# A change to a kernel

A Trainium2 kernel in raw Bass. Each change is traced through the code before it is run; then its result is given, and at the end why.

## The inputs

From the reference program:

~~~python
D_MODEL = 1024
BATCH = 1
SEQ = 1024
DEPTH = 1
DEC_BATCH = 8
DEC_SEQ = 16
PAST_LEN = 256
CHUNK = 64
EPS = 1e-6
SSM_HEADS = 32
SSM_HEADDIM = 64
D_INNER = SSM_HEADS * SSM_HEADDIM
D_STATE = 128
SSM_GROUPS = 8
HEADS_PER_GROUP = SSM_HEADS // SSM_GROUPS
CONV_W = 4
CONV_DIM = D_INNER + 2 * SSM_GROUPS * D_STATE
GROUP_NORM_DIM = D_INNER // SSM_GROUPS
N_HEADS = 16
N_KV = 4
HEAD_DIM = 64
Q_PER_KV = N_HEADS // N_KV
WINDOW = 128
WIN_CHUNKS = WINDOW // CHUNK
ATTN_DIM = N_HEADS * HEAD_DIM
KV_DIM = N_KV * HEAD_DIM
ATTN_SCALE = HEAD_DIM ** -0.5
PEER_HEADS = 8
N_KEYS = 128
N_EXPERTS = N_KEYS * N_KEYS
PEER_TOPK = 16
D_KEY = 256
D_HALF = D_KEY // 2
PEER_BLOCK = 256
OFF_XBC = D_INNER
OFF_DT = OFF_XBC + CONV_DIM
OFF_Q = OFF_DT + SSM_HEADS
OFF_K = OFF_Q + ATTN_DIM
OFF_V = OFF_K + KV_DIM
OFF_GATE = OFF_V + KV_DIM
IN_DIM = OFF_GATE + 2 * D_MODEL
kernel_name = "hybrid_ssd_swa_peer_stream_step"
~~~

The reference program's inputs, by name, type and shape:

~~~text
x_prompt: float32 [1, 1024, 1024]
x_sample: float32 [8, 16, 1024]
cache_attn_k: float32 [1, 8, 128, 4, 64]
cache_attn_v: float32 [1, 8, 128, 4, 64]
state_conv: float32 [1, 8, 3, 4096]
state_ssm: float32 [1, 8, 32, 64, 128]
c_prompt: float32 [1, 1024]
c_sample: float32 [8, 1024]
ada_w: float32 [1, 1024, 6144]
ada_b: float32 [1, 6144]
norm1_g: float32 [1, 1024]
w_in: float32 [1, 1024, 9760]
conv_w: float32 [1, 4, 4096]
conv_b: float32 [1, 4096]
dt_bias: float32 [1, 32]
a_log: float32 [1, 32]
d_skip: float32 [1, 32]
ssm_norm_g: float32 [1, 2048]
attn_sinks: float32 [1, 16]
w_branch_ssm: float32 [1, 2048, 1024]
w_branch_attn: float32 [1, 1024, 1024]
w_out: float32 [1, 1024, 1024]
norm2_g: float32 [1, 1024]
peer_wq: float32 [1, 1024, 2048]
peer_keys: float32 [1, 8, 2, 128, 128]
peer_u: float32 [1, 16384, 1024]
peer_v: float32 [1, 16384, 1024]
final_g: float32 [1024]
~~~

## The kernel

This version passes the check below. Parts that the changes do not touch are left out, as marked.

~~~python
import concourse.bass as bass
from concourse import mybir
from contextlib import ExitStack
P = 128
D = 1024
KD = D // P
SEQ = 1024
NB, TS = 8, 16
T = SEQ + NB * TS
NT = T // P
HALF = P // 2
NC_ = 1 + NB
# ... lines 13 to 23 left out
H, HD, N = 32, 64, 128
G, R = 8, 4
INNER, CONV = H * HD, H * HD + 2 * G * N
TAPS = 4
NKV, QH, DH = 4, 4, 64
# ... lines 29 to 43 left out
ds = bass.ds
START = 1
# ... lines 46 to 49 left out
class Steps:
    def __init__(self, eng, sem, per_turn=0, turn=0, before=0):
        self.eng, self.sem, self.per_turn, self.turn = eng, sem, per_turn, turn
        self.before = self.n = before
    def step(self, ins):
        ins.then_inc(self.sem, 1)
# ... lines 56 to 58 left out
    def link(self, ins):
        self.step(ins)
        self.wait()
    def close(self):
        assert self.n - self.before == self.per_turn, (self.n - self.before, self.per_turn)
def open_(nc, ctx):
# ... lines 65 to 74 left out
    def sem(name, n=None, at=START):
        got = [nc.alloc_semaphore(name if n is None else f"{name}{i}") for i in range(n or 1)]
# ... lines 77 to 81 left out
        return got[0] if n is None else got
# ... lines 83 to 86 left out
def finish_modulation(nc, dve, per, raw, first, end, added):
    mod, n = per["mod"], end - first
    nc.vector.tensor_tensor(mod[:, first:end], raw, per["ada_b"][:, first:end].unsqueeze(2).to_broadcast([P, n, NC_]), ALU.add).then_inc(added, 1)
    dve.wait_ge(added, 1 + START)
    for which, at in ((0, KD), (1, 4 * KD)):
        if first <= at < end:
            nc.vector.scalar_tensor_tensor(out=per["gain"][:, which], in0=mod[:, at:at + KD], scalar=1.0,
                                           in1=per["norm_g"][:, which].unsqueeze(2).to_broadcast([P, KD, NC_]), op0=ALU.add, op1=ALU.mult)
def per_token(v, k):
    return v[:, k, 1:NC_].unsqueeze(2).to_broadcast([P, NB, TS])
def samples(x):
    return x[:, SEQ:T].rearrange("p (b t) -> p b t", t=TS)
def phase_front(nc, io, per, hi, lo, w_first, w_first2, ps):
# ... lines 100 to 102 left out
    with ExitStack() as ctx:
# ... lines 104 to 113 left out
        squared, added, summed, rooted, rec_r, spread_r = (sem("fr_" + n) for n in ("squared", "added", "summed", "rooted", "rec", "spread"))
# ... lines 115 to 209 left out
        def _(dve):
            v, ch = nc.vector, Steps(dve, chain)
            for k in range(1, KD):
                dve.wait_ge(squared, k + 1 + START)
                dve.wait_ge(added, k - 1 + START)
                v.tensor_tensor(total[:], total[:], sq[:, k % 2], ALU.add).then_inc(added, 1)
# ... lines 216 to 222 left out
            v.tensor_tensor(mod[:, 0:M], turned_ps[:, 0:M * NC_].rearrange("p (m c) -> p m c", c=NC_), bias[:, 0:M].unsqueeze(2).to_broadcast([P, M, NC_]), ALU.add).then_inc(mod_r, 1)
            dve.wait_ge(mod_r, 1 + START)
            v.scalar_tensor_tensor(out=gain[:, 0], in0=mod[:, KD:M], scalar=1.0, in1=g1[:, 0].unsqueeze(2).to_broadcast([P, KD, NC_]), op0=ALU.add, op1=ALU.mult).then_inc(mod_r, 1)
            dve.wait_ge(mod_r, 2 + START)
            dve.wait_ge(normed, KD + START)
            def move(k):
# ... lines 229 to 232 left out
                v.tensor_tensor(samples(out[:, b]), samples(out[:, b]), per_token(mod[:, 0:KD], k), ALU.add).then_inc(moved, 1)
# ... lines 234 to 260 left out
def phase_projection(nc, io, per, h, scr, vec, w, w2, ps):
# ... lines 262 to 266 left out
    PADP, PADS = TAPS - 1 + SEQ, TAPS - 1 + TS
    with ExitStack() as ctx:
# ... lines 269 to 386 left out
        def _(act):
# ... lines 388 to 412 left out
            def take_raw(i, s, more):
# ... lines 414 to 417 left out
                nc.scalar.copy(raw[:, s, PADP:].rearrange("p (b t) -> p b t", t=PADS)[:, :, TAPS - 1:],
                               ps[:, s, 2, SEQ - 2 * CW:CW].rearrange("p (b t) -> p b t", t=TS)).then_inc(evac[s], 1)
# ... lines 420 to 442 left out
        def _(dve):
# ... lines 444 to 453 left out
            ch.link(v.tensor_tensor(raw_dt[:], vd[:, :, KV:KV + H], rows[:, 0].unsqueeze(1).to_broadcast([P, NT, H]), ALU.add))
# ... lines 455 to 457 left out
            ch.link(v.scalar_tensor_tensor(out=dt[:], in0=raw_dt[:], scalar=0.0, in1=t2[:], op0=ALU.max, op1=ALU.add))
            ch.link(v.tensor_tensor(na[:], dt[:], rate[:].unsqueeze(1).to_broadcast([P, NT, H]), ALU.mult))
# ... lines 460 to 477 left out
            for n, x in ((0, a_[:]), (1, pv[:, 0, 0:NT * H].rearrange("p (t h) -> p t h", t=NT)), (2, dt[:])):
                v.tensor_copy(vec[:, :, n].rearrange("p g t r -> p t g r"), by_group(x))
            def decays_to_end():
                dve.wait_ge(dc_end, 1 + START)
                v.tensor_tensor(vec[:, :, 3].rearrange("p g t r -> p t g r"), by_group(toend[:]), by_group(dt[:]), ALU.mult)
            def convolve(i, more):
                ch = Steps(dve, chains, 12, i, before=1)
                for s in range(2):
# ... lines 486 to 493 left out
                    views = ((rp, lambda j: rp[:, j:j + SEQ], lambda a: a[:, s, 0:SEQ]),
                             (rs, lambda j: rs[:, :, j:j + TS], lambda a: samples(a[:, s])))
                    bufs = (acc, acc2, acc, acc2)
                    for j in range(TAPS):
                        for _, src, dst in views:
                            if j == 0:
                                ins = nc.vector.tensor_scalar(dst(bufs[0]), src(0), cwt[:, s, 0:1], cwt[:, s, TAPS:TAPS + 1], ALU.mult, ALU.add)
                            else:
                                ins = nc.vector.scalar_tensor_tensor(out=dst(bufs[j]), in0=src(j), scalar=cwt[:, s, j:j + 1], in1=dst(bufs[j - 1]), op0=ALU.mult, op1=ALU.add)
                        if j < TAPS - 1:
                            ch.link(ins)
                        else:
                            ins.then_inc(conv_ready[s], 1)
                    ch.step(nc.vector.tensor_copy(tail_p[:, ds(m, 1)].rearrange("p m t -> p (m t)"), rp[:, SEQ:PADP]))
                    nc.vector.tensor_copy(tail_s[:, ds(m, 1)].rearrange("p m (b t) -> p (m b) t", t=TAPS - 1), rs[:, :, TS:PADS]).then_inc(tail_done[s], 1)
# ... lines 509 to 514 left out
def ssd_groups(nc, io, per, scr, vec, h):
    LAST = NT - 1
    CH = 18
    W = R * HD
# ... lines 519 to 521 left out
    PAIRS = NB // 2
    with ExitStack() as ctx:
        sb, pb, sem = open_(nc, ctx)
        xT, bT, cT, zT = sb("sd_xT", [P, 2, 2, T]), sb("sd_bT", [P, 2, T]), sb("sd_cT", [P, 2, T]), sb("sd_zT", [P, 2, T])
        h0 = sb("sd_h0", [P, NB, W])
        hp = sb("sd_h", [P, W])
        vg = sb("sd_vec", [P, 2, 4, NT, R])
        skip, gain = sb("sd_skip", [P, G, 2]), sb("sd_gain", [P, G, 2])
        sg = sb("sd_skip_gain", [P, 2, 2, 2])
# ... lines 531 to 533 left out
        seg, ea, cts = (sb("sd_" + n, [P, 2, R, P]) for n in ("seg", "ea", "cts"))
        dec = mt = seg
        xe_own, bk_own, ea_own = sb("sd_xe_own", [P, W]), sb("sd_bk_own", [P, N]), sb("sd_ea_own", [P, NB, R])
# ... lines 537 to 539 left out
        psY = pb("sd_psY", [P, 2, 512])
# ... lines 541 to 546 left out
        x_in, z_in, h_in = sem("sd_in", 2), sem("sd_z_in"), sem("sd_h_in")
        small = sem("sd_small")
        vg_ready = sem("sd_vg", 2)
        tr, cum = sem("sd_tr", 2), sem("sd_cum", 2)
        xdt_r, bk_r, seg_r, ea_r, dec_r, mt_r, cts_r = (sem("sd_" + n, 2) for n in ("xdtr", "bkr", "segr", "ear", "decr", "mtr", "ctsr"))
        y_r, s_r, y_read, h_done = (sem("sd_" + n, 2) for n in ("yr", "sr", "yread", "hdone"))
        bkb_r, state_mm, state_mul, state_r = (sem("sd_" + n) for n in ("bkbr", "statemm", "statemul", "stater"))
        sq_r, sum_r, var_r, root_r, rec_r, spread_r, used_r = (sem("sd_" + n) for n in ("sqr", "sumr", "varr", "rootr", "recr", "spreadr", "usedr"))
        y_out, y_st, hs_st, hp_st = sem("sd_yout", 2), sem("sd_yst", 2), sem("sd_hsst"), sem("sd_hpst")
        yg_r = sem("sd_yg")
        chain = sem("sd_chain")
        block = begin(nc, ctx)
        ident, ones = per["const"][:, C_ID:C_ID + P], per["const"][:, C_ONE:C_ONE + P]
        tri = [per["const"][:, C_TRI + n * P:C_TRI + (n + 1) * P] for n in range(2)]
        neg = [per["const"][:, C_NEG + n * P:C_NEG + (n + 1) * P] for n in range(2)]
        def chunk(i, s, c):
            k = s * NT + c
            return k % 2, i * (CH // 2) + k // 2, int(c == LAST), slice(c * P, (c + 1) * P)
        def previous(i, s, c):
            k = s * NT + c - 1
            return k % 2, i * (CH // 2) + k // 2 + 1
# ... lines 568 to 576 stand in the diff
            with eng.Fori(1, G // 2 - 1) as i:
                group(i, 0, (i - 1, 1), (i, 1))
                group(i, 1, (i, 0), (i + 1, 0))
            group(G // 2 - 1, 0, (G // 2 - 2, 1), (G // 2 - 1, 1))
            group(G // 2 - 1, 1, (G // 2 - 1, 0), None)
        def after_step(i, s, c, nxt):
            return (i, s, c + 1) if c < LAST else (nxt + (0,) if nxt else None)
        @block.sync
        def _(sp):
            tile_of = lambda src, m: src[ds(m, 1)].rearrange("m p t -> p (m t)")
            def load_x(i, s):
                g = i * 2 + s
                for j in range(2):
                    sp.dma_start(xT[:, s, j], tile_of(scr["xbc"], g * 2 + j)).then_inc(x_in[s], 16)
                sp.dma_start(bT[:, s], tile_of(scr["xbc"], g + INNER // P)).then_inc(x_in[s], 16)
                sp.dma_start(cT[:, s], tile_of(scr["xbc"], g + (INNER // P + G))).then_inc(x_in[s], 16)
            def load_gate(i, s, j):
                sp.dma_start(fw[:], io["w_main"][ds((i * 2 + s) * 2 + (TG + j), 1)].rearrange("m p k c -> p (m k) c")).then_inc(fw_in, 16)
            def group(i, s, before, nxt):
                g = i * 2 + s
                sp.wait_ge(fw_lo[0], g + 1 + START)
                load_gate(i, s, 1)
                if nxt:
                    if before:
                        sp.wait_ge(yg_r, g + START)
                    load_x(*nxt)
                    sp.wait_ge(fw_lo[1], g + 1 + START)
                    load_gate(*nxt, 0)
                if before:
# ... lines 606 to 608 left out
                if before:
# ... lines 610 to 617 left out
        def _(pe):
            mm = nc.tensor.matmul
            def prepare(i, s, c):
                q, u, ms, at = chunk(i, s, c)
                if c == 0:
                    pe.wait_ge(x_in[s], i * 64 + 64 + START)
                    pe.wait_ge(vg_ready[s], i + 1 + START)
# ... lines 625 to 627 left out
                for j in range(2):
                    nc.tensor.transpose(psT[:, q, j * P:(j + 1) * P], xT[:, s, j, at], ident)
# ... lines 630 to 633 left out
                pe.wait_ge(ea_r[pq], n + START)
                for r in range(R):
                    last = mm(psA[:, r * P:(r + 1) * P], vg[:, s, 0, c, r:r + 1].to_broadcast([P, P]), tri[ms], start=True, stop=True)
# ... lines 637 to 648 left out
            def scan(i, s, c):
# ... lines 650 to 653 left out
                pe.wait_ge(y_read[q], u + START)
                pe.wait_ge(h_done[q], u + START)
                if c == LAST:
                    pe.wait_ge(h_in, i * 32 + (s + 1) * 16 + START)
                elif c > 0:
                    pq, n = previous(i, s, c)
                    pe.wait_ge(h_done[pq], n + START)
                for r in range(R):
                    o = psY[HD * (r % 2):HD * (r % 2) + HD, q, (r // 2) * P:(r // 2 + 1) * P]
                    if c == LAST:
                        for b in range(NB):
                            t = slice(b * TS, (b + 1) * TS)
                            mm(o[:, t], h0[:, b, r * HD:(r + 1) * HD], cts[:, q, r, t], start=(b == 0), stop=False, skip_group_check=True)
                    elif c > 0:
                        mm(o, hp[:, r * HD:(r + 1) * HD], cts[:, q, r], start=True, stop=False)
                    last = mm(o, xdt[:, q, r * HD:(r + 1) * HD], mt[:, q, r], start=(c == 0), stop=True, skip_group_check=(c == LAST))
                last.then_inc(y_r[q], 1)
                if c < LAST:
                    pe.wait_ge(bk_r[q], u + 1 + START)
                    mm(psY[:, q, 256:512], bk[:, q], xe[:, q], start=True, stop=True).then_inc(s_r[q], 1)
                else:
                    pe.sem_inc(s_r[q], 1)
            def states(i, s, p):
                g, n = i * 2 + s, (i * 2 + s) * PAIRS + p
                pe.wait_ge(bkb_r, n + 1 + START)
                if p < 2:
                    pe.wait_ge(used_r, g * NV + START)
                else:
                    pe.wait_ge(state_r, n - 1 + START)
                for e in range(2):
                    last = mm(psR[:, p % 2, e * W:(e + 1) * W], bkb[:, p % 2, e], xe_own[:], start=True, stop=True)
                last.then_inc(state_mm, 1)
            def variances(i, s):
                g = i * 2 + s
                pe.wait_ge(sum_r, g + 1 + START)
                pe.wait_ge(state_r, (g + 1) * PAIRS + START)
                for c in range(NT):
                    last = mm(psR[:, 0, c:c + 1], sq[:, 0, c * P:(c + 1) * P], ones[:, 0:1], start=True, stop=True)
                last.then_inc(var_r, 1)
            def spread(i, s, first, end):
                g = i * 2 + s
                pe.wait_ge(rec_r, g + 1 + START)
                for n in range(first, end):
                    a, w = COLS[n]
                    if n >= 2:
                        pe.wait_ge(used_r, g * NV + n - 1 + START)
                    for t in range(w // P):
                        last = mm(psR[:, n % 2, t * P:(t + 1) * P], rs[:, a // P + t:a // P + t + 1].to_broadcast([P, P]), ident, start=True, stop=True)
                    last.then_inc(spread_r, 1)
            def group(i, s, before, nxt):
                for c in range(NT):
# ... lines 705 to 719 stand in the diff
            for p in range(PAIRS):
                states(*FINAL, p)
            variances(*FINAL)
            spread(*FINAL, 0, NV)
        @block.scalar
        def _(act):
            def decays(i, s, c):
                q, u, ms, at = chunk(i, s, c)
                act.wait_ge(tr[q], u + 1 + START)
                act.wait_ge(s_r[q], u + START)
                act.wait_ge(xdt_r[q], u + 1 + START)
                nc.scalar.copy(bk_own[:] if c == LAST else bk[:, q], psT[:, q, 2 * P:3 * P]).then_inc(bk_r[q], 1)
                act.wait_ge(cum[q], u + 1 + START)
                act.wait_ge(cts_r[q], u + START)
                act.wait_ge(h_done[q], u + START)
                act.wait_ge(seg_r[q], u + 1 + START)
                nc.scalar.activation(ea[:, q].rearrange("p r l -> p (r l)"), psA[:], ACT.Exp).then_inc(ea_r[q], 1)
                act.wait_ge(mt_r[q], u + START)
                for r in range(R):
                    last = nc.scalar.activation(dec[:, q, r], seg[:, q, r], ACT.Exp, bias=vg[:, s, 1, c, r:r + 1])
                last.then_inc(dec_r[q], 1)
            def rows_of(i, s, p, first=False):
                q, u, _, _ = chunk(i, s, LAST)
                n = (i * 2 + s) * PAIRS + p
                act.wait_ge(bk_r[q], u + 1 + START)
                if p >= 2 or not first:
                    act.wait_ge(state_mm, n - 1 + START)
                for e in range(2):
                    b = 2 * p + e
                    last = nc.scalar.activation(bkb[:, p % 2, e], bk_own[:], ACT.Copy, scale=per["const"][:, C_BM + b:C_BM + b + 1])
                last.then_inc(bkb_r, 1)
# ... lines 751 to 753 left out
            def store_states(i, s):
                g = i * 2 + s
                act.wait_ge(state_r, (g + 1) * PAIRS + START)
                act.dma_start(io["ssm_sample"][ds(g, 1)].rearrange("g n b w -> n (g b) w"), h0[:]).then_inc(hs_st, 16)
            def roots(i, s):
                g = i * 2 + s
                act.wait_ge(var_r, g + 1 + START)
                act.wait_ge(spread_r, g * NV + START)
# ... lines 762 to 765 left out
                if not first:
                    act.wait_ge(f_mm, g * 2 * PIECES - (1 - j) * PIECES + START)
                nc.scalar.copy(fw2[0][:, j], fw[:]).then_inc(fw_hi[j], 1)
            def take_gates(i, s, n):
                g, b = i * 2 + s, n % 2
                act.wait_ge(f_mm, g * 2 * PIECES + n + 1 + START)
                act.wait_ge(f_st[b], (g * PIECES + n // 2) * 16 + START)
                nc.scalar.copy(fo[:, b], psF[:, 0:CW]).then_inc(f_out, 1)
                act.wait_ge(f_out, g * 2 * PIECES + n + 1 + START)
                m, at = n // PIECES, slice(n % PIECES * CW, (n % PIECES + 1) * CW)
                act.dma_start(scr["plain"][ds(g * 2 + (TG + m), 1), :, at].rearrange("m p t -> p (m t)"), fo[:, b]).then_inc(f_st[b], 16)
            def store_y(i, s):
                act.wait_ge(y_out[s], i + 1 + START)
                act.dma_start(scr["ynorm"][ds((i * 2 + s) * 2, 2)].rearrange("m p t -> p m t"), y[:, s]).then_inc(y_st[s], 16)
            def store_last_state(i, s):
                q, u, _, _ = chunk(i, s, LAST - 1)
                act.wait_ge(h_done[q], u + 1 + START)
                act.dma_start(io["ssm_prompt"][ds(i * 2 + s, 1)].rearrange("g n w -> n (g w)"), hp[:]).then_inc(hp_st, 16)
            def group(i, s, before, nxt):
                for c in range(NT):
                    following = after_step(i, s, c, nxt)
# ... lines 787 to 794 stand in the diff
                            roots(*before)
                            store_states(*before)
                        if c == 7:
                            store_y(*before)
                    if c == 1:
                        round_gate_weights(i, s, 1, before is None)
                    if c == 6 and nxt:
                        round_gate_weights(*nxt, 0)
# ... lines 803 to 814 stand in the diff
            roots(*FINAL)
            store_states(*FINAL)
            store_y(*FINAL)
            for b in range(2):
                act.wait_ge(f_st[b], G * PIECES * 16 + START)
            for s in range(2):
                act.wait_ge(y_st[s], G // 2 * 16 + START)
            act.wait_ge(hs_st, G * 16 + START)
            act.wait_ge(hp_st, G * 16 + START)
        @block.gpsimd
        def _(pool):
            with pool.Fori(0, G // 2) as i:
                for s in range(2):
                    for c in range(NT):
                        q, u, ms, at = chunk(i, s, c)
                        pool.wait_ge(ea_r[q], u + 1 + START)
                        pool.wait_ge(y_r[q], u + START)
                        if c == 0:
                            pool.wait_ge(x_in[s], i * 64 + 64 + START)
                        nc.gpsimd.tensor_tensor(cts[:, q], cT[:, s, at].unsqueeze(1).to_broadcast([P, R, P]), ea[:, q], ALU.mult).then_inc(cts_r[q], 1)
        @block.vector
        def _(dve):
            v = nc.vector
            PER = 2 * (2 + (LAST - 1))
            def reciprocals(i, s):
                g = i * 2 + s
                dve.wait_ge(root_r, g + 1 + START)
                v.reciprocal(rs[:], rs[:]).then_inc(rec_r, 1)
            def normalize(i, s, n):
                g = i * 2 + s
                a, w = COLS[n]
                dve.wait_ge(spread_r, g * NV + n + 1 + START)
                if n == 0:
                    dve.wait_ge(yg_r, g + 1 + START)
                    dve.wait_ge(sq_r, g + 1 + START)
                for j in range(2):
                    ins = v.scalar_tensor_tensor(out=y[:, s, j, a:a + w], in0=y[:, s, j, a:a + w], scalar=sg[:, s, 1, j:j + 1],
                                                 in1=psR[:, n % 2, 0:w], op0=ALU.mult, op1=ALU.mult)
                ins.then_inc(used_r, 1)
                if n == NV - 1:
                    dve.wait_ge(used_r, (g + 1) * NV + START)
                    dve.sem_inc(y_out[s], 1)
            def rest_of_gate_weights(i, s, j):
                dve.wait_ge(fw_hi[j], i * 2 + s + 1 + START)
                v.tensor_tensor(fw2[1][:, j], fw[:], fw2[0][:, j].bitcast(F32), ALU.subtract).then_inc(fw_lo[j], 1)
# ... lines 860 to 871 stand in the diff
                    out.rearrange("p (r d) -> p r d", d=HD), psT[:, q, 0:W].rearrange("p (r d) -> p r d", d=HD),
                    vg[:, s, kind, c].unsqueeze(2).to_broadcast([P, R, HD]), ALU.mult)
                dve.wait_ge(cum[q], u + 1 + START)
                dve.wait_ge(y_r[q], u + START)
                v.tensor_tensor(seg[:, q], psA[:].rearrange("p (r l) -> p r l", r=R),
# ... lines 877 to 882 stand in the diff
                scaled(xe_own[:] if c == LAST else xe[:, q], 3).then_inc(xdt_r[q], 1)
            def masked(i, s, c):
                q, u, ms, at = chunk(i, s, c)
                dve.wait_ge(dec_r[q], u + 1 + START)
                dve.wait_ge(bk_r[q], u + 1 + START)
                dve.wait_ge(y_r[q], u + START)
                v.tensor_tensor(mt[:, q], dec[:, q], psT[:, q, 3 * P:4 * P].unsqueeze(1).to_broadcast([P, R, P]), ALU.mult).then_inc(mt_r[q], 1)
            def after_scan(ch, i, s, c):
# ... lines 891 to 918 stand in the diff
                if p == 0:
                    dve.wait_ge(h_in, g * 16 + 16 + START)
                    dve.wait_ge(h_done[q], u + 1 + START)
                pair = h0[:, 2 * p:2 * p + 2]
                hv = pair.rearrange("p b (r d) -> p b r d", d=HD)
                v.tensor_tensor(hv, hv, ea_own[:, 2 * p:2 * p + 2].unsqueeze(3).to_broadcast([P, 2, R, HD]), ALU.mult).then_inc(state_mul, 1)
                dve.wait_ge(state_mul, n + 1 + START)
                dve.wait_ge(state_mm, n + 1 + START)
                both = pair.rearrange("p b w -> p (b w)")
                v.tensor_tensor(both, both, psR[:, p % 2], ALU.add).then_inc(state_r, 1)
            def gated(i, s):
                g = i * 2 + s
                q, u, _, _ = chunk(i, s, LAST)
                dve.wait_ge(y_read[q], u + 1 + START)
                dve.wait_ge(z_in, g * 32 + 32 + START)
                v.tensor_tensor(y[:, s], y[:, s], zT[:], ALU.mult).then_inc(yg_r, 1)
            def group(i, s, before, nxt):
                ch = Steps(dve, chain, PER, i, before=2 + s * PER // 2)
                for c in range(NT):
# ... lines 938 to 963 stand in the diff
            masked(0, 0, 0)
            over_groups(dve, group)
            for p in range(PAIRS):
                update_states(*FINAL, p)
                if p == 1:
                    add_squares(*FINAL)
            reciprocals(*FINAL)
            for n in range(NV):
                normalize(*FINAL, n)
def phase_attention(nc, io, per, scr):
    SCALE = DH ** -0.5
    LAST = NT - 1
    K2 = 2 * P
    with ExitStack() as ctx:
        sb, pb, sem = open_(nc, ctx)
        qT, kT = sb("at_qT", [DH, 2, QH, T]), sb("at_kT", [DH, 2, T])
        v, vn = sb("at_v", [P, 2, NT, DH]), sb("at_vnew", [TS, 2, NB, DH])
        kc, vc = sb("at_kc", [DH, 2, NB, P]), sb("at_vc", [P, 2, NB, DH])
        sink_p, sink_s = sb("at_sink_p", [P, NKV, QH]), sb("at_sink_s", [P, NKV])
        sink = sb("at_sink", [P, 2, 2, QH])
# ... lines 984 to 986 left out
        qs = sb("at_qs", [DH, 2, NB, QH * TS])
# ... lines 988 to 993 left out
        s_r, m_r, nm_r, es_r, p_r, pn_r, pt_r, ptc_r, o_r, oc_r = (
# ... lines 995 to 1003 left out
        def halves(c):
            return ((1, P),) if c == 0 else ((0, P), (1, P if c < LAST else TS))
        @block.sync
        def _(sp):
            sp.dma_start(sink_p[:], io["sink_prompt"][:]).then_inc(small, 16)
            sp.dma_start(sink_s[:], io["sink_sample"][:]).then_inc(small, 16)
            with sp.Fori(0, NKV // 2) as i:
                for s in range(2):
# ... lines 1012 to 1016 left out
                    sp.dma_start(vn[:, s], scr["vd"][:, LAST, ds(g * DH, DH)].rearrange("(b t) d -> t b d", t=TS)).then_inc(kv_in[s], 16)
                    sp.dma_start(kc[:, s], io["k_cache"][ds(g, 1)].rearrange("g d b k -> d (g b) k")).then_inc(kv_in[s], 16)
                    sp.dma_start(vc[:, s], io["v_cache"][ds(g, 1)].rearrange("g k b d -> k (g b) d")).then_inc(kv_in[s], 16)
            for n, t in (("k_prompt", NT - 2), ("k_sample", LAST)):
# ... lines 1021 to 1023 left out
        def _(pe):
            mm = nc.tensor.matmul
            def scores(i, s, c):
# ... lines 1027 to 1031 left out
                if c < LAST:
# ... lines 1033 to 1035 left out
                else:
                    pe.wait_ge(qs_r[s], i + 1 + START)
                    pe.wait_ge(kv_in[s], i * 64 + 64 + START)
                    for b in range(NB):
                        at = slice(SEQ + b * TS, SEQ + (b + 1) * TS)
# ... lines 1041 to 1043 left out
                        last = mm(psS[rows, q, b // 2, P:P + TS], own, kT[:, s, at], start=True, stop=True)
                last.then_inc(s_r[q], 1)
# ... lines 1046 to 1055 left out
            def values(i, s, c):
# ... lines 1057 to 1062 left out
                if c < LAST:
                    for h, n in halves(c):
                        last = mm(psO[0:DH, q], v[:, s, c - 1 + h], pT[:, q, h], start=(h == int(c == 0)), stop=(h == 1))
                else:
                    for b in range(NB):
                        rows = slice(b * 64, (b + 1) * 64)
                        mm(psO[0:DH, q, rows], vc[:, s, b], pT[:, q, 0, rows], start=True, stop=False)
                        last = mm(psO[0:DH, q, rows], vn[:, s, b], pT[0:TS, q, 1, rows], start=False, stop=True)
                last.then_inc(o_r[q], 1)
            with pe.Fori(0, NKV // 2) as i:
                for s in range(2):
                    scores(i, s, 0)
                    scores(i, s, 1)
                    for c in range(NT):
                        if c < LAST - 1:
# ... lines 1078 to 1081 left out
                    values(i, s, LAST)
        def columns(c):
            return slice(P, K2) if c == 0 else (slice(0, K2) if c < LAST else slice(0, P + TS))
        @block.scalar
        def _(act):
            with act.Fori(0, NKV // 2) as i:
# ... lines 1088 to 1106 left out
                def outputs(s, c):
                    q, u = tile_(s, c)
                    u = i * NT + u
                    if c == 0:
                        act.wait_ge(o_st[s], i * 16 + START)
                    act.wait_ge(o_r[q], u + 1 + START)
                    src = psO[0:DH, q]
                    if c < LAST:
                        ins = nc.scalar.copy(o[:, s, :, c * P:(c + 1) * P], src.rearrange("d (r t) -> d r t", r=QH))
                    else:
                        ins = nc.scalar.copy(o[:, s, :, SEQ:T].rearrange("d r (b t) -> d r b t", t=TS), src.rearrange("d (b r t) -> d r b t", r=QH, t=TS))
                    ins.then_inc(oc_r[q], 1)
                for s in range(2):
                    act.wait_ge(qk_in[s], i * 32 + 32 + START)
                    nc.scalar.copy(qs[:, s].rearrange("d b (r t) -> d r b t", r=QH), qT[:, s, :, SEQ:T].rearrange("d r (b t) -> d r b t", t=TS)).then_inc(qs_r[s], 1)
                    exps(s, 0)
                    for c in range(NT):
                        if c < LAST:
                            exps(s, c + 1)
                        turned(s, c)
                        if c > 0:
                            outputs(s, c - 1)
                    outputs(s, LAST)
                    for e in range(2):
                        k = s * NT + LAST - e
# ... lines 1132 to 1136 left out
        def _(dve):
            vv = nc.vector
            dve.wait_ge(small, 32 + START)
            with dve.Fori(0, NKV // 2) as i:
                ch = Steps(dve, chain, 2 * (2 + 4 * NT), i)
                for s in range(2):
# ... lines 1143 to 1145 left out
                    def maxima(c):
# ... lines 1147 to 1150 left out
                        dve.wait_ge(s_r[q], u + 1 + START)
                        dve.wait_ge(p_r[q], u + START)
                        if c < LAST:
                            ins = vv.tensor_tensor(s_[:, q, :, ks], psS[:, q, :, ks], amask[:, ks].unsqueeze(1).to_broadcast([P, QH, n]), ALU.add)
                        else:
                            ins = vv.tensor_copy(s_[:, q, :, ks], psS[:, q, :, ks])
                        ins.then_inc(m_r[q], 1)
                        dve.wait_ge(m_r[q], u + 1 + START)
                        ch.link(vv.tensor_reduce(mx[:, q], s_[:, q, :, ks], AX.X, ALU.max))
                        sk = sink[:, s, int(c == LAST)]
# ... lines 1161 to 1163 left out
                    def normalize(c):
# ... lines 1165 to 1170 left out
                        ch.link(vv.tensor_tensor(den[:, q], den[:, q], es[:, q], ALU.add))
                        ch.link(vv.reciprocal(den[:, q], den[:, q]))
                        vv.tensor_tensor(pr[:, q, :, ks], pr[:, q, :, ks], den[:, q].unsqueeze(2).to_broadcast([P, QH, n]), ALU.mult).then_inc(pn_r[q], 1)
                    maxima(0)
                    maxima(1)
                    for c in range(NT):
                        normalize(c)
                        if c < LAST - 1:
# ... lines 1179 to 1183 left out
def phase_branches(nc, io, per, scr):
# ... lines 1185 to 1187 left out
    with ExitStack() as ctx:
# ... lines 1189 to 1219 left out
        def _(sp):
# ... lines 1221 to 1239 left out
            for j in range(4):
                for m in range(MT):
# ... lines 1242 to 1246 left out
                    elif j < 3:
# ... lines 1248 to 1251 left out
        def _(act):
# ... lines 1253 to 1273 left out
            for j in range(4):
                for m in range(MT):
# ... lines 1276 to 1282 left out
                    elif j < 3:
# ... lines 1284 to 1294 left out
                    elif j == 2:
# ... lines 1296 to 1328 left out
        def _(dve):
# ... lines 1330 to 1337 left out
            def add_squares(m):
# ... lines 1339 to 1341 left out
                v.tensor_tensor(total, total, sq, ALU.add).then_inc(added, 1)
            def finish(j, i, s):
# ... lines 1344 to 1352 left out
                elif m >= 2:
                    dve.wait_ge(squared, m - 1 + START)
                dve.wait_ge(mm[s], n + 1 + START)
                if j == 1:
                    v.tensor_tensor(cut(out[:, s]), banks(ps[:, s]), cut(ex[:, 1]), ALU.add).then_inc(scaled[s], 1)
# ... lines 1358 to 1362 left out
                else:
                    v.tensor_scalar(cut(out[:, s, 0:2 * CW]), ps[:, s, 0:2, 0:CW], g1[:, s, 0:1], None, ALU.mult)
                    v.tensor_scalar(out[:, s, 2 * CW:SEQ], ps[:, s, 2, 0:SEQ - 2 * CW], g1[:, s, 0:1], None, ALU.mult)
                    v.tensor_tensor(samples(out[:, s]), ps[:, s, 2, SEQ - 2 * CW:CW].rearrange("p (b t) -> p b t", t=TS),
                                    g1[:, s, 1:NC_].unsqueeze(2).to_broadcast([P, NB, TS]), ALU.mult).then_inc(scaled[s], 1)
                dve.wait_ge(scaled[s], n + 1 + START)
                v.tensor_tensor(out[:, s], out[:, s], ex[:, 1 if j == 2 else 0], ALU.add).then_inc(done[s], 1)
# ... lines 1370 to 1377 left out
            for j in range(4):
                for m in range(MT):
# ... lines 1380 to 1384 left out
                    elif j < 3:
# ... lines 1386 to 1398 left out
        at = ctx.enter_context(nc.sbuf_tensor("picked_at", [P, ST, HK], U32))
# ... lines 1400 to 1410 left out
def phase_norm2(nc, io, per, scr, hd, hg, rows):
    with ExitStack() as ctx:
# ... lines 1413 to 1416 left out
        spread_r, normed, chain, moved, scaled, made, rest, turned, kept = (
            sem("n2_" + n) for n in ("spread", "normed", "chain", "moved", "scaled", "made", "rest", "turned", "kept"))
# ... lines 1419 to 1461 left out
        def _(dve):
            v, ch = nc.vector, Steps(dve, chain)
            dve.wait_ge(spread_r, 1 + START)
            def move(k):
# ... lines 1466 to 1473 left out
                v.tensor_tensor(samples(out[:, b]), samples(out[:, b]), per_token(mod[:, shift_at:shift_at + KD], k), ALU.add).then_inc(moved, 1)
# ... lines 1475 to 1499 left out
def phase_picks(nc, io, per, scr, hd, hg, picks, at, share):
# ... lines 1501 to 1505 left out
    with ExitStack() as ctx:
# ... lines 1507 to 1564 left out
        def _(pe):
# ... lines 1566 to 1590 left out
            def period(n, s, before, turns=True):
                for k in range(KD):
# ... lines 1593 to 1595 left out
                    if k == 3 and before:
# ... lines 1597 to 1616 left out
        def _(act):
# ... lines 1618 to 1640 left out
            def period(n, s, before, more, turns=True):
                if before:
# ... lines 1643 to 1649 left out
                if before:
# ... lines 1651 to 1673 left out
        def _(dve):
            v = nc.vector
            wide = lambda x: x.to_broadcast([P, NT, TOPK, TOPK])
            all_tiles = lambda x: x.unsqueeze(1).to_broadcast([P, NT, TOPK])
# ... lines 1678 to 1687 left out
            def best_sums(ch, i):
                a = 0
                while a < TOPK:
# ... lines 1691 to 1693 left out
                    ch.step(v.tensor_tensor(cells, val[:, 0, :, a:a + rows].unsqueeze(3).to_broadcast([P, NT, rows, w_]),
                                            val[:, 1, :, 0:w_].unsqueeze(2).to_broadcast([P, NT, rows, w_]), ALU.add))
# ... lines 1696 to 1698 left out
            def keys_of_best(ch, i):
# ... lines 1700 to 1702 left out
                ch.link(v.scalar_tensor_tensor(out=steps[:, :, 1:], in0=all_tiles(starts[:]), scalar=float(N_KEYS), in1=idx_f[:, 0], op0=ALU.mult, op1=ALU.add))
                ch.step(v.tensor_tensor(delta[:], steps[:, :, 1:], steps[:, :, 0:TOPK], ALU.subtract))
                ch.link(v.tensor_tensor(hot, wide(row_at[:].unsqueeze(3)), wide(starts[:].unsqueeze(1).unsqueeze(1)), ALU.is_ge))
                ch.link(v.tensor_tensor(hot, hot, wide(delta[:].unsqueeze(2)), ALU.mult))
                ch.link(v.tensor_reduce(code[:], hot, AX.X, ALU.add))
# ... lines 1708 to 1713 left out
                ch.link(v.tensor_tensor(hot, wide(place[:].unsqueeze(3)), wide(iota.unsqueeze(1).unsqueeze(1)), ALU.is_equal))
                ch.link(v.tensor_tensor(hot, hot, wide(idx_f[:, 1].unsqueeze(2)), ALU.mult))
                ch.link(v.tensor_reduce(kept(1), hot, AX.X, ALU.add))
            def head(i, before, more):
                ch = Steps(dve, chain)
                if before is not None:
                    best_sums(ch, before)
# ... lines 1721 to 1723 left out
                if before is not None:
                    keys_of_best(ch, before)
# ... lines 1726 to 1747 left out
            v.tensor_tensor(sums, sums, den[:].unsqueeze(2).to_broadcast([P, NT * PH, TOPK]), ALU.subtract).then_inc(e_in, 1)
            dve.wait_ge(e_out, 1 + START)
            ch.link(v.tensor_reduce(den[:], sums, AX.X, ALU.add))
            ch.link(v.reciprocal(den[:], den[:]))
            v.tensor_tensor(sums, sums, den[:].unsqueeze(2).to_broadcast([P, NT * PH, TOPK]), ALU.mult).then_inc(out_r, 1)
            gathered = lambda n: out[:, n, DT:NT].rearrange("p t h k -> p (t h k)")
            v.scalar_tensor_tensor(out=at[:].rearrange("p t j -> p (t j)"), in0=gathered(1), scalar=float(N_KEYS), in1=gathered(0), op0=ALU.mult, op1=ALU.add)
            dve.wait_ge(out_r, 1 + START)
            v.tensor_copy(share[:].rearrange("p t j -> p (t j)"), gathered(2))
def phase_gates(nc, io, per, scr, picks, u, u2, acc):
# ... lines 1758 to 1760 left out
    S = 4
    US, UP = NBAT // S, NBAT // 2
    with ExitStack() as ctx:
# ... lines 1764 to 1776 left out
        def _(dve):
            v = nc.vector
            def turn(t, first):
                for j in range(NBAT):
# ... lines 1781 to 1789 left out
                    keys = lambda n, c: (iota.unsqueeze(1).to_broadcast([P, c, P]), cur[:, h, n, at:at + c].unsqueeze(2).to_broadcast([P, c, P]))
# ... lines 1791 to 1815 left out
        def _(act):
# ... lines 1817 to 1828 left out
            def turn(t, more):
                for j in range(NBAT):
                    if j < NBAT - 2:
                        weigh(t, j + 2)
                    elif more:
# ... lines 1834 to 1855 left out
def phase_experts(nc, io, per, scr, hd, rows, at, share, acc, u, u2):
# ... lines 1857 to 1862 left out
    with ExitStack() as ctx:
        sb, pb, sem = open_(nc, ctx)
        acc_g = sb("ex_acc_rows", [P, ST, D])
        x_first = u[:].rearrange("p e k c -> p (e k c)")[:, 0:T].unsqueeze(1)
        fg, x_in, early_r = sb("fo_g", [P, KD]), sem("fo_xin", KD), sem("ex_early")
        early = rows[:].rearrange("p s d -> p (s d)")[:, 0:KEPT * TD].rearrange("p (k t) -> p k t", t=TD)
        with ExitStack() as ctx2:
# ... lines 1870 to 1893 left out
            def _(sp):
# ... lines 1895 to 1911 left out
                def batch(b, more_u, gates, more_v):
                    if gates is not None:
# ... lines 1914 to 2079 left out
            def _(dve):
# ... lines 2081 to 2095 left out
                def add_sums(b, j):
                    a = (j % 2) * HW
                    dve.wait_ge(sum_mm, b * SUMS + j + 1 + START)
                    v.tensor_tensor(acc[:, j // 2, a:a + HW], acc[:, j // 2, a:a + HW], pv[:, 0:HW], ALU.add).then_inc(sum_r, 1)
# ... lines 2100 to 2103 left out
                def add_rows(b, m):
# ... lines 2105 to 2108 left out
                    v.scalar_tensor_tensor(out=acc_g[:, s], in0=vr[:, s], scalar=wt[:, m:m + 1], in1=acc_g[:, s], op0=ALU.mult, op1=ALU.add).then_inc(row_r[s], 1)
# ... lines 2110 to 2168 left out
def finish_output(nc, io, per, scr, acc, acc_g, x_first, x_in, fg):
    LP = SEQ - TD
    with ExitStack() as ctx:
# ... lines 2172 to 2191 left out
        def _(dve):
            v, mod = nc.vector, per["mod"]
            for k in range(KD):
                g, b = mod[:, 5 * KD + k, 0:1], k % 2
                dve.wait_ge(x_in[k], 32 + START if k == 0 else 16 + START)
                v.scalar_tensor_tensor(out=x[k][:, 0:TD], in0=acc[k], scalar=g, in1=x[k][:, 0:TD], op0=ALU.mult, op1=ALU.add)
# ... lines 2198 to 2200 left out
                v.tensor_tensor(late[:, b].rearrange("p (b t) -> p b t", t=TS), pst[:, b, LP:].rearrange("p (b t) -> p b t", t=TS),
                                per_token(mod[:, 5 * KD:6 * KD], k), ALU.mult).then_inc(scaled, 1)
                v.scalar_tensor_tensor(out=x[k][:, TD:SEQ], in0=pst[:, b, 0:LP], scalar=g, in1=x[k][:, TD:SEQ], op0=ALU.mult, op1=ALU.add)
                dve.wait_ge(scaled, k + 1 + START)
                v.tensor_tensor(x[k][:, SEQ:T], x[k][:, SEQ:T], late[:, b], ALU.add).then_inc(x_r, 1)
# ... lines 2206 to 2236 left out
def build(nc, io, outs):
    io = dict(io, **outs)
    with ExitStack() as ctx:
# ... lines 2240 to 2251 left out
        with nc.sbuf_tensor("const", [P, C_N], F32) as const:
            front = dict(per, const=const)
            with nc.sbuf_tensor("h_hi", [P, KD, T], F32R) as hi, nc.sbuf_tensor("h_lo", [P, KD, T], F32R) as lo, \
                    nc.sbuf_tensor("decay_vec", [P, G, 4, NT, R], F32) as vec:
                with nc.sbuf_tensor("pr_w", [P, 2, KD, P], F32) as w, nc.sbuf_tensor("pr_w_hi", [P, 2, KD, P], F32R) as w_hi, \
                        nc.sbuf_tensor("pr_w_lo", [P, 2, KD, P], F32R) as w_lo, nc.psum_tensor("pr_ps", [P, 2, 3, 512], F32) as ps:
                    phase_front(nc, io, front, hi, lo, w, (w_hi, w_lo), ps)
                    phase_projection(nc, io, front, (hi, lo), scr, vec, w, (w_hi, w_lo), ps)
                ssd_groups(nc, io, front, scr, vec, (hi, lo))
# ... lines 2261 to 2263 left out
def kernel(**inputs):
# ... lines 2265 to 2272 left out
    def constants():
# ... lines 2274 to 2277 left out
        for n, size in enumerate((P, TS)):
# ... lines 2279 to 2286 left out
        out[:, C_BM:C_BM + NB] = i[:, None] // TS == np.arange(NB)[None]
# ... lines 2288 to 2294 left out
    arrays = {
# ... lines 2296 to 2312 left out
        "sink_sample": np.broadcast_to(sinks.T[None, :, None], (2, QH, TS, NKV)).reshape(P, NKV),
# ... lines 2314 to 2335 left out
    return (
        np.ascontiguousarray(y[:SEQ]).reshape(1, SEQ, D), np.ascontiguousarray(y[SEQ:]).reshape(NB, TS, D),
# ... lines 2338 to 2340 left out
        o["k_sample"].reshape(KV, NB, TS).transpose(1, 2, 0).reshape(1, NB, TS, NKV, DH),
        o["v_sample"].reshape(1, NB, TS, NKV, DH),
# ... lines 2343 to 2345 left out
~~~

## The check

Each version is built for the chip and then run in the instruction-level simulator with its race detector on. The run must end, and the outputs must be finite and agree with the reference within bounds. A version can fail by a data race, a semaphore race, a deadlock, NaN or inf, wrong values, a read of memory that it has not written, or a refusal by the build. The simulator fills memory that was never written with NaN and refuses most reads of bytes that still belong to an earlier tile. The race detector takes semaphore waits and drains, with what follows from them, as order. Queue order serves between TensorE's matmuls and transposes, except in the row-tile case below; on another engine it does not order a compute instruction's write after an earlier compute instruction's read, whatever the distance. It also counts as data races, when nothing orders them, two engines on one PSUM bank and 32-partition quadrant, reads included; two matmuls from different row tiles of one tiling mode into one bank and quadrant; and two Pool instructions in which different Q7 cores both read or both write the same 16 partitions, the cores being counted from each operand's start partition. A wait on an engine's compute instruction covers its earlier compute instructions. Most reads of SBUF or PSUM bytes last written under another tensor's name are refused, padding included.

## Change 1, to the kernel above

~~~diff
--- before.py
+++ after.py
@@ -568,9 +568,7 @@
         OPENING, FINAL = (0, 0), (G // 2 - 1, 1)
         NV = len(COLS)
         GATES = {0: 0, 1: 1, 3: 2, 5: 3, 6: 4, 7: 5}
-        STATES = {1: (0,), 2: (1, 2), 3: (3,)}
-        MASKS = {0: (0, 1), 1: (2,), 2: (3,)}
-        VAR_AT, SPREAD, USED = 4, {5: (0, 2), 6: (2, NV)}, {5: (0, 1), 6: (2,)}
+        VAR_AT, SPREAD, USED = PAIRS, {5: (0, 2), 6: (2, NV)}, {6: (0, 1), 7: (2,)}
         def over_groups(eng, group):
             group(0, 0, None, (0, 1))
             group(0, 1, OPENING, (1, 0))
@@ -705,15 +703,14 @@
                     following = after_step(i, s, c, nxt)
                     if following:
                         prepare(*following)
-                    if before:
-                        for p in STATES.get(c, ()):
-                            states(*before, p)
-                        if c == VAR_AT:
-                            variances(*before)
-                        if c in SPREAD:
-                            spread(*before, *SPREAD[c])
+                    if before and c < PAIRS:
+                        states(*before, c)
+                    if before and c == VAR_AT:
+                        variances(*before)
                     if c in GATES:
                         gates(i, s, GATES[c])
+                    if before and c in SPREAD:
+                        spread(*before, *SPREAD[c])
                     scan(i, s, c)
             prepare(0, 0, 0)
             over_groups(pe, group)
@@ -787,8 +784,8 @@
                     if following:
                         decays(*following)
                     if before:
-                        for p in MASKS.get(c, ()):
-                            rows_of(*before, p, before is OPENING)
+                        if c < PAIRS - 1:
+                            rows_of(*before, c + 1, before is OPENING)
                         if c == 0:
                             squares(*before)
                         if c == VAR_AT:
@@ -803,12 +800,12 @@
                     if c in GATES:
                         take_gates(i, s, GATES[c])
                     if c == LAST:
+                        rows_of(i, s, 0, before is None)
                         store_last_state(i, s)
             round_gate_weights(0, 0, 0, True)
             decays(0, 0, 0)
             over_groups(act, group)
-            for p in range(2):
-                rows_of(*FINAL, p)
+            rows_of(*FINAL, 1)
             squares(*FINAL)
             for p in range(2, PAIRS):
                 rows_of(*FINAL, p)
@@ -860,12 +857,12 @@
             def add_squares(i, s):
                 dve.wait_ge(sq_r, i * 2 + s + 1 + START)
                 v.tensor_tensor(sq[:, 0], sq[:, 0], sq[:, 1], ALU.add).then_inc(sum_r, 1)
+            def decays_of(i, s):
+                v.tensor_copy(vg[:, s].rearrange("p k t r -> p (k t r)"), vec[:, ds(i * 2 + s, 1)].rearrange("p g k t r -> p (g k t r)")).then_inc(vg_ready[s], 1)
             def scalars_of(ch, i, s):
                 g = i * 2 + s
-                v.tensor_copy(vg[:, s].rearrange("p k t r -> p (k t r)"), vec[:, ds(g, 1)].rearrange("p g k t r -> p (g k t r)")).then_inc(vg_ready[s], 1)
                 ch.step(v.tensor_copy(sg[:, s, 0], skip[:, ds(g, 1)].rearrange("p g j -> p (g j)")))
                 ch.link(v.tensor_copy(sg[:, s, 1], gain[:, ds(g, 1)].rearrange("p g j -> p (g j)")))
-                dve.wait_ge(vg_ready[s], i + 1 + START)
             def before_scan(i, s, c):
                 q, u, ms, at = chunk(i, s, c)
                 scaled = lambda out, kind: v.tensor_tensor(
@@ -877,6 +874,8 @@
                                 neg[ms].unsqueeze(1).to_broadcast([P, R, P]), ALU.add).then_inc(seg_r[q], 1)
                 dve.wait_ge(tr[q], u + 1 + START)
                 dve.wait_ge(s_r[q], u + START)
+                if c == 0:
+                    dve.wait_ge(vg_ready[s], i + 1 + START)
                 if c == LAST:
                     dve.wait_ge(state_mm, (i * 2 + s) * PAIRS + START)
                 scaled(xdt[:, q], 2)
@@ -891,28 +890,30 @@
                 q, u, ms, at = chunk(i, s, c)
                 g = i * 2 + s
                 dve.wait_ge(y_r[q], u + 1 + START)
-                if c < LAST:
-                    dve.wait_ge(s_r[q], u + 1 + START)
+                def outputs():
+                    for j in range(2):
+                        ins = v.scalar_tensor_tensor(out=y[:, s, j, at], in0=xT[:, s, j, at], scalar=sg[:, s, 0, j:j + 1],
+                                                     in1=psY[:, q, j * P:(j + 1) * P], op0=ALU.mult, op1=ALU.add)
+                    ins.then_inc(y_read[q], 1)
                 if c == 0:
                     dve.wait_ge(x_in[s], i * 64 + 64 + START)
                     dve.wait_ge(y_st[s], i * 16 + START)
-                for j in range(2):
-                    ins = v.scalar_tensor_tensor(out=y[:, s, j, at], in0=xT[:, s, j, at], scalar=sg[:, s, 0, j:j + 1],
-                                                 in1=psY[:, q, j * P:(j + 1) * P], op0=ALU.mult, op1=ALU.add)
-                ins.then_inc(y_read[q], 1)
-                if c == LAST:
-                    dve.wait_ge(ea_r[q], u + 1 + START)
-                    v.tensor_copy(ea_own[:].unsqueeze(3), ea[:, q].rearrange("p r (b t) -> p b r t", t=TS)[:, :, :, TS - 1:TS]).then_inc(h_done[q], 1)
-                    return
-                if c == 0:
+                    outputs()
+                    dve.wait_ge(s_r[q], u + 1 + START)
                     dve.wait_ge(hp_st, g * 16 + START)
                     v.tensor_copy(hp[:], psY[:, q, 256:512]).then_inc(h_done[q], 1)
-                else:
+                elif c < LAST:
                     hv = hp[:].rearrange("p (r d) -> p r d", d=HD)
                     pq, n = previous(i, s, c)
                     dve.wait_ge(h_done[pq], n + START)
+                    dve.wait_ge(s_r[q], u + 1 + START)
                     ch.link(v.tensor_tensor(hv, hv, ea[:, q, :, P - 1:P].to_broadcast([P, R, HD]), ALU.mult))
                     v.tensor_tensor(hp[:], hp[:], psY[:, q, 256:512], ALU.add).then_inc(h_done[q], 1)
+                    outputs()
+                else:
+                    outputs()
+                    dve.wait_ge(ea_r[q], u + 1 + START)
+                    v.tensor_copy(ea_own[:].unsqueeze(3), ea[:, q].rearrange("p r (b t) -> p b r t", t=TS)[:, :, :, TS - 1:TS]).then_inc(h_done[q], 1)
             def update_states(i, s, p):
                 g, n = i * 2 + s, (i * 2 + s) * PAIRS + p
                 q, u, _, _ = chunk(i, s, LAST)
@@ -938,26 +939,31 @@
                     following = after_step(i, s, c, nxt)
                     if following:
                         before_scan(*following)
-                    after_scan(ch, i, s, c)
-                    if following:
-                        masked(*following)
                     if before:
+                        if c < PAIRS:
+                            update_states(*before, c)
                         if c == 1:
                             add_squares(*before)
-                        for p in STATES.get(c, ()):
-                            update_states(*before, p)
-                        if c == VAR_AT:
+                        if c == VAR_AT + 1:
                             reciprocals(*before)
                         for n in USED.get(c, ()):
                             normalize(*before, n)
                     if c == 3:
                         rest_of_gate_weights(i, s, 1)
-                    if c == 7 and nxt:
-                        rest_of_gate_weights(*nxt, 0)
-                        scalars_of(ch, *nxt)
+                    if nxt:
+                        if c == 4:
+                            decays_of(*nxt)
+                        if c == 7:
+                            rest_of_gate_weights(*nxt, 0)
+                        if c == LAST:
+                            scalars_of(ch, *nxt)
+                    if following:
+                        masked(*following)
+                    after_scan(ch, i, s, c)
                     if c == LAST:
                         gated(i, s)
             dve.wait_ge(small, 32 + START)
+            decays_of(0, 0)
             scalars_of(Steps(dve, chain), 0, 0)
             rest_of_gate_weights(0, 0, 0)
             before_scan(0, 0, 0)
~~~

### Trace

1. The hunks in order.
- Constants: `STATES` and `MASKS` go, `VAR_AT = PAIRS` = 4 (same value), `USED` moves to trips 6 and 7.
- PE `group`: `states(*before, c)` for c = 0..3, one trip earlier; `spread` moves behind `gates`. Touches psR, bkb, xe_own, state_mm.
- ACT `group`: `rows_of(*before, c + 1)` for c = 0..2, and p = 0 of the own group at c == LAST; the FINAL tail starts from p = 1. Touches bkb, bk_own, bkb_r.
- DVE `scalars_of` is split: `decays_of` copies vg; the vg_ready wait leaves it.
- `before_scan`: gains a vg_ready wait at c == 0.
- `after_scan`: `outputs()` is called first at c == 0, after the state update in the middle, first at LAST. The common s_r wait becomes one wait per branch. Touches psY, hp, y, y_read, h_done.
- DVE `group`: updates first, then weights and scalars, `masked(following)`, and `after_scan` last.

2. Sizes. T = 1024 + 128 = 1152, NT = 9, LAST = 8, NB = 8, PAIRS = 4. G = 8, so `over_groups` runs (0,0), (0,1), a loop, (3,0), (3,1). For chunk k = s*9 + c, q = k % 2 and u = i*9 + k//2.

3. The opening. `decays_of(0, 0)` increments vg_ready[0] before `before_scan(0, 0, 0)`, whose new `dve.wait_ge(vg_ready[s], i + 1 + START)` stands ahead of both `scaled` calls. The earlier subtraction reads psA and neg, and its left-out operand lines are not printed here; seg is formed after PE's own vg_ready wait in `prepare`. The removed wait thus has its replacement before `scaled` reads vg.

4. Does `masked(following)` ahead of `after_scan(c)` stop progress? Trip (0,0,0): following is chunk 1, q = 1, u = 0. PE issues `prepare(1)` before `scan(0)`. ACT `decays(1)` needs tr[1], xdt_r[1], seg_r[1], cum[1] at 1, and s_r, cts_r, h_done, mt_r at 0. DVE `before_scan(1)` supplies xdt_r and seg_r before `masked(1)`. Nothing asks for `after_scan(0)`. Middle trip c = 4: following k = 5 asks h_done[1] and s_r[1] of k = 3, done a trip before. Trip 8: following is chunk 0 of the next group, which asks for c = 7. No cycle here.

5. States one trip early. PE at c = 0 runs `states(before, 0)`, which needs bkb_r n + 1; ACT gives it in `rows_of(i, s, 0)` at the previous group's c == LAST. That call waits only on bk_r and, when not first, state_mm n - 1, meaning the earlier user of bkb half 0. With `before is None` in group (0,0) that wait is skipped, n being 0. At c = 0 ACT does p = 1; at c = 1 p = 2 waits for state 0, issued by PE at c = 0. DVE `update_states(before, 0)` waits h_done of the previous LAST, raised by the preceding trip. `states(p=2)` waits state_r n - 1, which update 0 gives. This chain moves forward.

6. The variance chain. Squares at ACT c = 0 and add at DVE c = 1 feed `variances` at PE c = 4, which asks all four updates, the last at DVE c = 3. Roots are at ACT c = 4, reciprocals at DVE c = 5 before its `masked`. PE c = 5 spreads columns 0 and 1 behind `prepare(6)`, which `before_scan(6)` needs; so DVE reaches the reciprocals. At c = 6 column 2 needs `used_r` of column 0, done by DVE at c = 6 after `before_scan(7)`, whose `prepare(7)` precedes the spread. COLS itself is left out; the three-element `USED` fits NV = 3.

7. vg and sg overwritten. At c = 4 `decays_of(nxt)` writes vg[s'], last read by the `before` group's chunk 8. Its PE readers lie behind y_r values waited on since, and the ACT bias readers behind dec_r. At c = 8 `scalars_of` writes sg[s']; its last reader is `normalize(before, 2)` at c = 7, which ends in `dve.wait_ge(used_r, (g + 1) * NV + START)`. Chain count: seven links for c = 1..7, then two, 9 per group, PER = 2*(2 + 7) = 18. The arithmetic holds.

8. psY in `after_scan`. `psY = pb("sd_psY", [P, 2, 512])` in fp32 is 2 KiB per q, one bank each. PE `scan` writes columns 0:256 and does `last.then_inc(y_r[q], 1)`; then for c < LAST it waits `bk_r[q]` and issues `mm(psY[:, q, 256:512], bk[:, q], xe[:, q], ...).then_inc(s_r[q], 1)`, in the same bank and on all 128 partitions. The old code waited s_r before any read of psY. Question: what holds `outputs()` behind that second matmul now?

9. Middle branch: `dve.wait_ge(s_r[q], u + 1 + START)` comes before the multiply, the add and `outputs()`, so each psY read follows the matmul. hp is rewritten only after y_r u + 1, hence after PE's hp reads; the next scan on this bank waits y_read and h_done both. LAST branch: PE issues only `pe.sem_inc(s_r[q], 1)`, with no matmul behind y_r, so its lone y_r wait suffices for psY.

10. Branch c == 0: DVE waits `y_r[q] >= u + 1 + START`, x_in, y_st, then `outputs()` reads `psY[:, q, j * P:(j + 1) * P]`, and only then comes `dve.wait_ge(s_r[q], u + 1 + START)`. First trip: q = 0, u = 0. y_r[0] is raised by the matmul before the state matmul, and covers only earlier PE work. x_in concerns DMA and y_st concerns ACT stores.

11. Could an earlier DVE wait imply it? `before_scan(1)` and `masked(1)` rest on `prepare(1)`, which precedes `scan(0)` on PE, and on ACT `decays(1)`, whose s_r[1] threshold is 0 there. None descends from s_r[0] reaching 1. bk_r[0], which lets the matmul issue, is early too. So the matmul writes bank 0 of psY while DVE may read it, with no semaphore between.

12. Disjoint columns do not help: the Trainium skill's PSUM page says a TensorE write and a VectorE read in one bank and quadrant collide even at different columns, and asks for a guard by bank. The check counts this as a data race.

13. Weighing. The opening trips reach `after_scan(0)` without a cycle, and the first group already has the unordered pair; it recurs at every group's chunk 0. No stall, space or legality fault was found ahead of it. The forecast is a PSUM bank conflict between PE's state matmul and DVE's `outputs()` at c == 0.

Verdict before the run: it fails with a data race (chance of passing: 4 in 100).

### Result

The version failed with a data race.

~~~text
PsumBankConflict: PSUM bank conflict (core 0): DVE READ(sd_psY) and the earlier PE WRITE(sd_psY) both use PSUM bank 3, partitions 0-31, and nothing orders them: the earlier instruction is PE instruction #4795 and engine DVE is only synchronized with PE instructions through #4794.
Prior Instruction I-2414 :  PE Matmult wait:S[sd_bkr0]>=2 out=[dt.float32@sd_psY_set+256:[[1024, 128], [1, 256]]] in=[dt.float32@sd_xe_set:[[512, 128], [1, 256]], dt.float32@sd_bk_set:[[256, 128], [1, 128]]] start_tensor_calc=True stop_tensor_calc=True tile_size=(128, 128) tile_position=(0, 0)  update:S[sd_sr0]++1
Current Instruction I-6877 : DVE TensorScalarPtr wait:S[sd_yst0]>=1 out=[dt.float32@sd_y_set:[[4608, 128], [1, 128]]] in=[dt.float32@sd_xT_set:[[4608, 128], [1, 128]], dt.float32@sd_skip_gain_set:[[8, 128], [1, 1]], dt.float32@sd_psY_set:[[1024, 128], [1, 128]]] op0=AluOpType.mult reverse0=False op1=AluOpType.add reverse1=False apply_transpose=False is_tensor_scalar_addr=False is_scalar_tensor_tensor=True is_tensor_tensor_scan=False negate_second_output=False 
~~~

## Trying a fix

Steps 10 and 11 found this fault: the PE Matmult into `sd_psY` at +256, updating `sd_sr0`, is the state matmul. DVE's TensorScalarPtr is `outputs()` at c == 0, synchronized only through PE #4794, not #4795. `s_r` must be awaited first; the other two branches need no change.

~~~diff
--- before.py
+++ after.py
@@ -899,6 +899,6 @@
                     dve.wait_ge(x_in[s], i * 64 + 64 + START)
                     dve.wait_ge(y_st[s], i * 16 + START)
+                    dve.wait_ge(s_r[q], u + 1 + START)
                     outputs()
-                    dve.wait_ge(s_r[q], u + 1 + START)
                     dve.wait_ge(hp_st, g * 16 + START)
                     v.tensor_copy(hp[:], psY[:, q, 256:512]).then_inc(h_done[q], 1)
~~~

With the wait first, both reads of `psY` at c == 0 follow the state matmul. That matmul waits on `bk_r`, which ACT raises in `decays` before this point, and on nothing that `outputs()` supplies, so the move closes no cycle. No count or space changes. A second fault could still hide in the moved states, spread or `vg` copies, whose left-out neighbours such as `squares` are not printed, but their printed waits hold. Chance of passing: 88 in 100.

The patched version passed the check.

The run confirms that waiting on `s_r` first removes the conflict and that no later fault fails the check; it was not run on a chip. This cures the fault, ordering each bank read behind the matmul. At c == 0 it gives up overlap of `outputs()` with the state matmul. At c == 0 three instructions read `psY`, the two of `outputs()` and the `hp` copy, and all three now follow the state matmul. No other printed place needs mending.

## Why change 1 failed

The deciding rule is in the check and on the Trainium skill's PSUM page: two engines on one bank and quadrant must be ordered, whatever the columns. Before the change, `if c < LAST:` with the `s_r` wait stood ahead of these same reads. A chip would be exposed too: the page says that a real overlap raises `PSUM_COLLISION` and mostly returns wrong data to the reader. Whether the two overlap in time there is not run.

The trace in hindsight. Steps 10 and 11 decided it, and the message confirms them.

Step 1 is false in "one wait per branch": only two of the three branches wait on `s_r`; the LAST branch has none. Step 8 is false in "waited s_r before any read of psY": the old wait stood under `if c < LAST:`, so at LAST it did not apply. Step 9 treats LAST correctly, as PE issues only `pe.sem_inc(s_r[q], 1)`. Step 1 is also false in "one trip earlier", which the opening of step 5 repeats: the old `STATES = {1: (0,), 2: (1, 2), 3: (3,)}` already ran states 2 and 3 at c = 2 and c = 3, so only states 0 and 1 move. The order that step 1 gives for DVE `group` leaves out `before_scan(*following)`, which stands ahead of the updates, and `gated(i, s)`, which follows `after_scan` at LAST. Step 3 is false in "subtraction" and in its left-out operand lines: the instruction that writes `seg` is an `ALU.add` of psA and neg, and the diff prints its last line. None of these slips touches the fault.

The chain count recomputes: 7 + 2 = 9 per group, 18 for the two groups that PER counts. Step 6 rests on the left-out COLS for NV = 3. The patched version keeps the reordered states, spreads and `masked`, and its pass supports the closures in steps 4 to 7. Recurrence in later groups follows from the code; not run.

To carry over. When a PSUM access is moved ahead of a semaphore wait, check whether that wait also ordered it against another engine's access to the same bank and 32-partition quadrant, even one at columns that the moved access does not touch.
